# Column-split final accumulation of the last FFN-out product in `pair` (new `ending_in` option and a column range in `mul`)

A Trainium2 kernel in Tile, reviewed for correctness before it was run.

## The reference

~~~python
import math
import jax, jax.numpy as jnp
from jax import lax
import numpy as np
D_MODEL = 2048
BATCH = 1
SEQ = 256
DEPTH = 1
HEAD_DIM = 128
N_MEM = 256
GRID_W = 64
DIL_PAIRS = ((128, 1), (512, 4), (2048, 16))
A_HEADS_PER_GROUP = 2
A_HEADS = A_HEADS_PER_GROUP * len(DIL_PAIRS)
A_BLOCK = 64
B_Q_HEADS = 6
B_KV_HEADS = 2
B_QBLOCK = 128
ROPE_THETA = 10000.0
C_HEADS = 4
N_BRANCH = 3
REL_BUCKETS = 32
REL_MAX_DIST = 1024
D_FF = -(-8 * D_MODEL // (3 * 256)) * 256
EPS = 1e-6
NEG = -1e30
A_W = A_HEADS * HEAD_DIM
A_OUT_W = A_HEADS_PER_GROUP * HEAD_DIM
B_QW = B_Q_HEADS * HEAD_DIM
B_KVW = B_KV_HEADS * HEAD_DIM
C_W = C_HEADS * HEAD_DIM
IN_SPLITS = (A_W, A_W, A_W, B_QW, B_KVW, B_KVW, C_W, N_BRANCH * D_MODEL)
IN_W = sum(IN_SPLITS)
kernel_name = "hybrid_gated_dilated_gqa_mem_encoder"
def rms_norm(x, g):
    xf = x.astype(jnp.float32)
    y = xf * lax.rsqrt(jnp.mean(xf * xf, axis=-1, keepdims=True) + EPS)
    return (y * g.astype(jnp.float32)).astype(x.dtype)
def split_heads(t, h):
    return t.reshape(t.shape[0], t.shape[1], h, HEAD_DIM)
def t5_bucket(rel):
    nb = REL_BUCKETS // 2
    ret = jnp.where(rel > 0, nb, 0)
    n = jnp.abs(rel)
    max_exact = nb // 2
    large = max_exact + (jnp.log(jnp.maximum(n, 1).astype(jnp.float32) / max_exact)
                         / math.log(REL_MAX_DIST / max_exact) * (nb - max_exact)).astype(jnp.int32)
    large = jnp.minimum(large, nb - 1)
    return ret + jnp.where(n < max_exact, n, large)
def dilated_group(q, k, v, bias_tab, window, dil):
    b, s, h, dh = q.shape
    L = s // dil
    radius = window // (2 * dil)
    n = b * dil
    def to_res(t):
        return t.reshape(b, L, dil, h, dh).transpose(0, 2, 1, 3, 4).reshape(n, L, h, dh)
    qr, kr, vr = to_res(q), to_res(k), to_res(v)
    nb = -(-L // A_BLOCK)
    lp = nb * A_BLOCK
    side = -(-radius // A_BLOCK)
    pad = side * A_BLOCK
    wk = (2 * side + 1) * A_BLOCK
    qb = jnp.pad(qr, ((0, 0), (0, lp - L), (0, 0), (0, 0))).reshape(n, nb, A_BLOCK, h, dh)
    def band(t):
        tp = jnp.pad(t, ((0, 0), (pad, lp - L + pad), (0, 0), (0, 0))).reshape(n, nb + 2 * side, A_BLOCK, h, dh)
        return jnp.concatenate([tp[:, i:i + nb] for i in range(2 * side + 1)], axis=2)
    kb, vb = band(kr), band(vr)
    rel = (jnp.arange(wk) - pad)[None, :] - jnp.arange(A_BLOCK)[:, None]
    bias = bias_tab[t5_bucket(rel * dil)].transpose(2, 0, 1).astype(jnp.float32)
    k_pos = jnp.arange(nb)[:, None] * A_BLOCK - pad + jnp.arange(wk)[None, :]
    valid = (jnp.abs(rel) <= radius)[None] & ((k_pos >= 0) & (k_pos < L))[:, None, :]
    sc = jnp.einsum('nbqhd,nbkhd->nbhqk', qb, kb, preferred_element_type=jnp.float32) / math.sqrt(dh)
    sc = jnp.where(valid[None, :, None], sc + bias[None, None], NEG)
    m = jnp.max(sc, axis=-1, keepdims=True)
    p = jnp.exp(sc - m)
    l = jnp.sum(p, axis=-1, keepdims=True)
    o = jnp.einsum('nbhqk,nbkhd->nbqhd', p, vb.astype(jnp.float32))
    o = o / l[..., 0].transpose(0, 1, 3, 2)[..., None]
    lse = (m + jnp.log(l))[..., 0].transpose(0, 1, 3, 2)
    o = o.reshape(n, lp, h, dh)[:, :L]
    lse = lse.reshape(n, lp, h)[:, :L]
    o = o.reshape(b, dil, L, h, dh).transpose(0, 2, 1, 3, 4).reshape(b, s, h, dh)
    lse = lse.reshape(b, dil, L, h).transpose(0, 2, 1, 3).reshape(b, s, h)
    return o, lse
def axial_rope_tables(s):
    rows = s // GRID_W
    r = jnp.repeat(jnp.arange(rows), GRID_W).astype(jnp.float32)
    c = jnp.tile(jnp.arange(GRID_W), rows).astype(jnp.float32)
    nf = HEAD_DIM // 4
    inv = ROPE_THETA ** (-jnp.arange(nf, dtype=jnp.float32) / nf)
    ang = jnp.concatenate([r[:, None] * inv, c[:, None] * inv], axis=-1)
    return jnp.cos(ang), jnp.sin(ang)
def apply_rope(x, cos, sin):
    b, s, h, dh = x.shape
    xf = x.astype(jnp.float32).reshape(b, s, h, dh // 2, 2)
    x0, x1 = xf[..., 0], xf[..., 1]
    c, sn = cos[None, :, None, :], sin[None, :, None, :]
    out = jnp.stack([x0 * c - x1 * sn, x0 * sn + x1 * c], axis=-1)
    return out.reshape(b, s, h, dh).astype(x.dtype)
def gqa_blocks(q, k, v):
    b, s, hq, dh = q.shape
    g = hq // B_KV_HEADS
    nblk = s // B_QBLOCK
    qb = q.reshape(b, nblk, B_QBLOCK, B_KV_HEADS, g, dh).transpose(1, 0, 2, 3, 4, 5)
    def one_block(qq):
        sc = jnp.einsum('bqkgd,bskd->bkgqs', qq, k, preferred_element_type=jnp.float32) / math.sqrt(dh)
        p = jax.nn.softmax(sc, axis=-1)
        return jnp.einsum('bkgqs,bskd->bqkgd', p, v.astype(jnp.float32)).astype(q.dtype)
    o = lax.map(one_block, qb)
    return o.transpose(1, 0, 2, 3, 4, 5).reshape(b, s, hq * dh)
def setup_inputs(seed: int = 0) -> dict:
    key = jax.random.key(seed)
    ks = jax.random.split(key, 24)
    f32 = jnp.float32
    def w(k, shape, fan_in):
        return jax.random.normal(k, shape, f32) * (fan_in ** -0.5)
    def gain(k, shape):
        return 1.0 + 0.05 * jax.random.normal(k, shape, f32)
    Dp = DEPTH
    return {
        "x": jax.random.normal(ks[0], (BATCH, SEQ, D_MODEL), f32),
        "mem": jax.random.normal(ks[1], (BATCH, N_MEM, D_MODEL), f32),
        "rel_bias": 0.5 * jax.random.normal(ks[2], (REL_BUCKETS, A_HEADS), f32),
        "g_mix": gain(ks[3], (Dp, D_MODEL)),
        "w_in": w(ks[4], (Dp, D_MODEL, IN_W), D_MODEL),
        "g_qa": gain(ks[5], (Dp, HEAD_DIM)),
        "g_ka": gain(ks[6], (Dp, HEAD_DIM)),
        "g_qb": gain(ks[7], (Dp, HEAD_DIM)),
        "g_kb": gain(ks[8], (Dp, HEAD_DIM)),
        "g_mem": gain(ks[9], (Dp, D_MODEL)),
        "w_mem_kv": w(ks[10], (Dp, D_MODEL, 2 * C_W), D_MODEL),
        "g_qc": gain(ks[11], (Dp, HEAD_DIM)),
        "g_kc": gain(ks[12], (Dp, HEAD_DIM)),
        "w_br_a": w(ks[13], (Dp, A_OUT_W, D_MODEL), A_OUT_W),
        "w_br_b": w(ks[14], (Dp, B_QW, D_MODEL), B_QW),
        "w_br_c": w(ks[15], (Dp, C_W, D_MODEL), C_W),
        "w_o": w(ks[16], (Dp, D_MODEL, D_MODEL), D_MODEL),
        "g_ffn": gain(ks[17], (Dp, D_MODEL)),
        "w_ffn_in": w(ks[18], (Dp, D_MODEL, 2 * D_FF), D_MODEL),
        "w_ffn_out": w(ks[19], (Dp, D_FF, D_MODEL), D_FF),
    }
def reference(x, mem, rel_bias, g_mix, w_in, g_qa, g_ka, g_qb, g_kb, g_mem, w_mem_kv,
              g_qc, g_kc, w_br_a, w_br_b, w_br_c, w_o, g_ffn, w_ffn_in, w_ffn_out):
    b, s, _ = x.shape
    cos, sin = axial_rope_tables(s)
    offs = np.cumsum((0,) + IN_SPLITS)
    for layer in range(DEPTH):
        h = rms_norm(x, g_mix[layer])
        proj = h @ w_in[layer]
        qa, ka, va, qb, kb, vb, qc, gt = [proj[..., offs[i]:offs[i + 1]] for i in range(len(IN_SPLITS))]
        qa = rms_norm(split_heads(qa, A_HEADS), g_qa[layer])
        ka = rms_norm(split_heads(ka, A_HEADS), g_ka[layer])
        va = split_heads(va, A_HEADS)
        outs, lses = [], []
        for gi, (win, dil) in enumerate(DIL_PAIRS):
            sl = slice(gi * A_HEADS_PER_GROUP, (gi + 1) * A_HEADS_PER_GROUP)
            o, lse = dilated_group(qa[:, :, sl], ka[:, :, sl], va[:, :, sl], rel_bias[:, sl], win, dil)
            outs.append(o)
            lses.append(lse)
        wgt = jax.nn.softmax(jnp.stack(lses), axis=0)
        oa = jnp.sum(wgt[..., None] * jnp.stack(outs), axis=0).reshape(b, s, A_OUT_W).astype(x.dtype)
        qb = apply_rope(rms_norm(split_heads(qb, B_Q_HEADS), g_qb[layer]), cos, sin)
        kb = apply_rope(rms_norm(split_heads(kb, B_KV_HEADS), g_kb[layer]), cos, sin)
        ob = gqa_blocks(qb, kb, split_heads(vb, B_KV_HEADS))
        mkv = rms_norm(mem, g_mem[layer]) @ w_mem_kv[layer]
        kc = rms_norm(split_heads(mkv[..., :C_W], C_HEADS), g_kc[layer])
        vc = split_heads(mkv[..., C_W:], C_HEADS)
        qc = rms_norm(split_heads(qc, C_HEADS), g_qc[layer])
        sc = jnp.einsum('bqhd,bmhd->bhqm', qc, kc, preferred_element_type=jnp.float32) / math.sqrt(HEAD_DIM)
        pc = jax.nn.softmax(sc, axis=-1)
        oc = jnp.einsum('bhqm,bmhd->bqhd', pc, vc.astype(jnp.float32)).reshape(b, s, C_W).astype(x.dtype)
        gates = jax.nn.sigmoid(gt.astype(jnp.float32)).reshape(b, s, N_BRANCH, D_MODEL)
        merged = (gates[:, :, 0] * (oa @ w_br_a[layer]).astype(jnp.float32)
                  + gates[:, :, 1] * (ob @ w_br_b[layer]).astype(jnp.float32)
                  + gates[:, :, 2] * (oc @ w_br_c[layer]).astype(jnp.float32)).astype(x.dtype)
        x = x + merged @ w_o[layer]
        hf = rms_norm(x, g_ffn[layer]) @ w_ffn_in[layer]
        x = x + (jax.nn.silu(hf[..., :D_FF]) * hf[..., D_FF:]) @ w_ffn_out[layer]
    return x
_drawn_inputs = setup_inputs
def setup_inputs(seed=0):
    import zlib
    import numpy as np
    out = dict(_drawn_inputs(seed))
    spreads = {}
    factors = {'g_mix': 6.194,
     'g_qa': 8.0,
     'g_ka': 8.0,
     'g_qb': 8.0,
     'g_kb': 8.0,
     'g_mem': 8.0,
     'g_qc': 8.0,
     'g_kc': 8.0,
     'g_ffn': 8.0}
    for name, (base, spread) in spreads.items():
        noise = np.random.default_rng([zlib.crc32(name.encode()), seed]).standard_normal(out[name].shape)
        drawn = base * np.exp(spread * noise) if base else spread * noise
        out[name] = __import__('jax').numpy.asarray(drawn.astype(out[name].dtype))
    for name, factor in factors.items():
        out[name] = (out[name] * factor).astype(out[name].dtype)
    return out
~~~

## The kernel before

This version passed the check below.

Parts that the change does not touch are left out, as marked.

~~~python
import math
from contextlib import ExitStack
import numpy as np
import concourse.bass as bass
import concourse.tile as tile
from concourse import mybir
from concourse.masks import make_identity
from concourse._compat import with_exitstack
F32 = mybir.dt.float32
F32R = mybir.dt.float32r
I32 = mybir.dt.int32
AF = mybir.ActivationFunctionType
ALU = mybir.AluOpType
AX = mybir.AxisListType
P = 128
S = 256
T = S // P
D = 2048
KT = D // P
HD = 128
DFF = 5632
NC = 512
KF = DFF // P
PK = 2
AHEAD = 4
HEAD_GAINS = ("qa", "ka", "qb", "kb", "qc", "kc")
HEAD_LAG, SM_LAG, EVAC_LAG, PV_LAG = 5, 6, 3, 2
EPS = 1e-6
SCALE = 1.0 / math.sqrt(HD)
NEG = -1e30
A_HEADS, B_HEADS, B_KV, C_HEADS = 6, 6, 2, 4
DILS = ((64, 1), (64, 4), (64, 16))
BUCKETS, MAX_DIST = 32, 1024
GRID_W, THETA = 64, 10000.0
RELS = 2 * S - 1
_OFF = {"qa": 0, "ka": 6, "va": 12, "qb": 18, "kb": 24, "vb": 26, "qc": 28}
SLOTS = [(s[:2], int(s[2])) for s in """
    qc0 qc1 qc2 qc3  kb0 qb0 qb1 qb2  kb1 qb3 qb4 vb0  qb5 vb1 va0 va2
    ka0 ka2 ka4 qa0  qa2 qa4 ka1 ka3  ka5 qa1 qa3 qa5  va4 va1 va3 va5""".split()]
MEM_SLOTS = [("kc", _i) for _i in range(4)] + [("vc", _i) for _i in range(4)]
STEPS_GATE = [
# ... lines 42 to 44 left out
STEPS_O = ("l0 X0 . r0 W0 . P0 Y0 . Q0 .", "Z0 D2 H0 D3 d2 D6 d3 D7 D4 D5", "d6 d7 d4 d5")
STEPS_O2 = ("l0 X0 . r0 W0 . P0 Y0 . Q0 .", "Z0 D2 H0 D3 d2 D4 D5 d3 D6 D7", "d4 d5 d6 d7")
STEPS_FFN0 = ("l0 l1 X0 X1 . r0 W0 . r1 W1 . P0 P1 . Y0 Q0 Q1 Y1", "Z0 Z1 D6 H0 D7 H1 D4 D5", "d6 d7 d4 d5")
STEPS_FFN = ("l0 l1 X0 X1 . r0 W0 r1 W1 P0 P1 . Y0 Y1 . Q0 Q1 .", "Z0 Z1 D4 H0 D5 H1 D6 D7", "d4 d5 d6 d7")
STEPS_LAST = ("l0 l1 X0 X1 . r0 W0 . r1 W1 . P0 P1 . Y0 Q0 Q1 Y1", "Z0 Z1 H0 H1 D4 D5", "d4 d5")
STEPS_LAST2 = ("l0 l1 X0 X1 . r0 W0 r1 W1 P0 P1 . Y0 Q0 Q1 Y1", "Z0 Z1 D4 H0 D5 H1 d4 d5", "")
class InOrder:
# ... lines 52 to 68 left out
    def follow(self, ins):
        if self.on:
            last = self.before.get(ins.ins.engine)
            if last is not None:
                self.tc.add_manual_dep(ins.ins, last, mybir.DependencyInfo(mybir.DependencyClass.NoSync,
# ... lines 74 to 77 left out
def encoder_block(ctx: ExitStack, tc: tile.TileContext, a: dict, out: bass.AP):
    nc = InOrder(tc)
    const = ctx.enter_context(tc.tile_pool(name="const", bufs=1))
    small = ctx.enter_context(tc.tile_pool(name="small", bufs=4))
    wp = ctx.enter_context(tc.tile_pool(name="wp", bufs=4))
    rp = ctx.enter_context(tc.tile_pool(name="rp", bufs=6, side="right"))
    big = ctx.enter_context(tc.tile_pool(name="big", bufs=11, side="right"))
    mid = ctx.enter_context(tc.tile_pool(name="mid", bufs=5, side="right"))
    dram = ctx.enter_context(tc.tile_pool(name="dram", bufs=1, space=bass.MemoryType.DRAM))
    heads = ExitStack()
    early = heads.enter_context(tc.tile_pool(name="early", bufs=1))
    small.tile([P, 16], F32, name="fill", bufs=1)
    psum = ctx.enter_context(tc.tile_pool(name="psum", bufs=4, space=bass.MemoryType.PSUM))
    def s8(shape, name, dt=F32R, pool=None):
        return (pool or big).tile(shape, dt, name=name, tag="s8")
    def s4(shape, name, dt=F32):
        return mid.tile(shape, dt, name=name, tag="s4")
    def bank(name, tag="at"):
        return psum.tile([P, NC], F32, name=name, tag=tag, bufs=2 if tag in ("c1", "tp") else 4)
    def split(hi, lo, src, scale=None):
        if scale is None:
            nc.scalar.activation(hi, src, AF.Copy)
# ... lines 100 to 103 left out
    def root_of(v, shape, to):
        y = small.tile(shape, F32, name="rs_y")
        h = small.tile(shape, I32, name="rs_h")
        nc.follow(nc.vector.tensor_scalar(h, v.bitcast(I32), 1, None, op0=ALU.logical_shift_right))
        nc.follow(nc.vector.tensor_scalar(y.bitcast(I32), h, -1.0, float(0x5F3759DF), op0=ALU.mult, op1=ALU.add))
        for _ in range(3):
            yield 1
            t = small.tile(shape, F32, name="rs_t")
            y2 = small.tile(shape, F32, name="rs_y")
# ... lines 113 to 122 left out
    def row_scale(ss, r):
        v = small.tile([P, T], F32, name="rs_v")
# ... lines 125 to 162 left out
    def load(src, k0, nk, parts=1, between=None):
        place = free.pop(0)
        raw = place[0].tile([P, PK, NC], F32, name=place[1], bufs=1)
        place_of[id(raw)] = raw, place
        c = k0 % PK * NC
        for k in range(0, nk, nk // parts):
            n = nk // parts
            if k and between:
                between(k0 + k)
            nc.sync.dma_start(out=raw[:, k:k + n].rearrange("p k n -> p (k n)"),
                              in_=src[k0 // PK][:, c + k * NC:c + (k + n) * NC])
        return raw
    made = [0]
    def product(src, lhs, nk, head=(), beside={}):
# ... lines 177 to 179 left out
        while k0 < nk:
            n = head[0] if head else min(PK, nk - k0)
            head = head[1:]
            if k0 in beside:
                start(beside[k0])
            lhs(k0)
            raw = load(src, k0, n)
            hi = wp.tile([P, PK, NC], F32R, name="whi", bufs=4)
            lo = wp.tile([P, PK, NC], F32R, name="wlo", bufs=4)
            split(hi[:, :n], lo[:, :n], raw[:, :n])
            release(raw)
            for i in range(n):
                k = k0 + i
                xh, xl = lhs(k)
                for t in range(T):
                    c = slice(t * P, (t + 1) * P)
                    nc.tensor.matmul(ps[t], lhsT=xh[:, c], rhs=hi[:, i], start=(k == 0), stop=False)
                    nc.tensor.matmul(ps[t], lhsT=xh[:, c], rhs=lo[:, i], start=False, stop=False)
                    nc.tensor.matmul(ps[t], lhsT=xl[:, c], rhs=hi[:, i], start=False, stop=(k == nk - 1))
                tick()
            k0 += n
        return ps
    def load_T(src, g, tag):
        tiles = [s8([P, 4, 2, S], tag) for _ in range(KT // 4)]
        raws, fetched, have = {}, set(), set()
        def get(k, fetch=False, n=2):
# ... lines 206 to 208 left out
            if k0 not in raws:
                raws[k0] = early.tile([P, 2, S], F32, name="rawT", bufs=4)
            if not fetched.intersection(ks):
                nc.sync.dma_start(out=raws[k0][:, ks[0] - k0:ks[0] - k0 + n],
                                  in_=src[k0 // 2].rearrange("p (k s) -> p k s", s=S)[:, ks[0] - k0:ks[0] - k0 + n])
            fetched.update(ks)
            if not fetch:
# ... lines 216 to 219 left out
            return tl[:, k % 4, 0], tl[:, k % 4, 1]
        get.tiles = tiles
        return get
    known = set()
    def row_sums(src, r, pace, name):
        ss = small.tile([P, T, 2], F32, name="rss", bufs=1)
        for t in range(T):
            for h in range(2):
                rows = s4([P, D // 2], "rows")
                nc.sync.dma_start(out=rows, in_=src[t * P:(t + 1) * P, h * (D // 2):(h + 1) * (D // 2)])
                yield pace
                nc.scalar.activation(rows, rows, AF.Square, accum_out=ss[:, t, h:h + 1])
        sr = small.tile([P, T], F32, name="ss", bufs=1)
# ... lines 233 to 235 left out
        known.add(name)
    def transposed(src, dst, g=None, lag=1, also=None):
        full = None
        for h in range(2):
# ... lines 240 to 242 left out
            for k in range(2):
                for t in range(T):
                    nc.tensor.transpose(tp[:, k * S + t * P:k * S + (t + 1) * P],
                                        src[t][:, (2 * h + k) * P:(2 * h + k + 1) * P], ident)
            if g is None:
                d = dst(2 * h, 2)
# ... lines 249 to 253 left out
            if also is not None:
                if full is None:
                    full = s4([P, 2, 4, P], "ffull")
                to, of = full[:, :, 2 * h:2 * h + 2], tp.rearrange("p (k t s) -> p k t s", t=T, s=P)
                if g is None:
                    nc.scalar.activation(to, of, AF.Copy)
                else:
                    for k in range(2):
                        nc.scalar.activation(to[:, k], of[:, k], AF.Copy, scale=g(2 * h + k))
        if also is not None:
            token_sums(full, also)
    def token_sums(full, to):
        raw = s4([P, 2, 4, P], "fraw")
        nc.vector.tensor_sub(raw[:, :, :2], full[:, :, :2], full[:, :, 1::2])
        nc.vector.tensor_sub(raw[:, :, 2], raw[:, :, 1], full[:, :, 0])
        nc.vector.tensor_add(raw[:, :, 3], raw[:, :, 2], full[:, :, 2])
        split(to[:, :, 0], to[:, :, 1], raw)
    gT = const.tile([P, 3, KT], F32, name="gT")
    nc.scalar.dma_start(out=gT, in_=a["g_rows"])
    ident = const.tile([P, P], F32, name="ident")
    make_identity(tc.nc, ident)
    idle = bank("idle", "tp")
    for _ in range(8):
        nc.tensor.matmul(idle[:, :P], lhsT=ident, rhs=ident, start=True, stop=True)
    two = const.tile([P, 2], F32, name="two")
    nc.vector.memset(two[:, :1], 1.0)
    nc.scalar.activation(two[:, 1:], two[:, :1], AF.Copy)
    gh = early.tile([P, 6, HD], F32, name="gh")
    rope = early.tile([P, 2, T, HD // 2], F32, name="rope")
    turns = early.tile([P, 2, 2, T, HD], F32, name="turns")
    relb = const.tile([P, A_HEADS], F32, name="relb")
    def constants():
        v = a["g_heads"]
        nc.sync.dma_start(out=gh, in_=bass.AP(tensor=v.tensor, offset=v.offset, ap=[[0, P], [HD, 6], [1, HD]]))
        yield 1
        nc.sync.dma_start(out=rope, in_=a["rope"])
# ... lines 290 to 292 left out
        for i, name in enumerate(("qb", "kb")):
            g = gh[:, HEAD_GAINS.index(name)].rearrange("p (d c) -> p d c", c=2)
            for c in range(2):
                to = [turns[:, i, w].rearrange("p t (d c) -> p t d c", c=2)[:, :, :, c] for w in range(2)]
                of = [g[:, :, k].unsqueeze(1).broadcast_to([P, T, HD // 2]) for k in (c, 1 - c)]
                nc.vector.tensor_mul(to[0], rope[:, 0], of[0])
                nc.vector.scalar_tensor_tensor(to[1], rope[:, 1], 2.0 * c - 1.0, of[1], op0=ALU.mult, op1=ALU.mult)
    def hold(n, steps):
        yield n
        yield from steps
    def fetch(get, pace):
        for k in range(0, KT, 2):
            get(k)
            yield pace
    bias = []
    def biases():
# ... lines 309 to 311 left out
        for g in range(3):
            oneh, ones = s4([P, NC], "oneh"), s4([P, NC], "ones", F32R)
            nc.sync.dma_start(out=oneh[:64], in_=a["onehot"][:, g])
            yield 3
            nc.scalar.activation(ones[:64], oneh[:64], AF.Copy)
            rep = small.tile([P, P], F32, name="rep", bufs=1)
            reps = small.tile([P, 2, P], F32R, name="reps", bufs=1)
            for i in range(2):
                nc.vector.tensor_copy(rep[:64, 64 * i:64 * i + 64],
                                      relb[:64, 2 * g + i:2 * g + i + 1].to_broadcast([64, 64]))
            ps = bank("bias_ps")
            split(reps[:64, 0], reps[:64, 1], rep[:64])
            for i in range(2):
                nc.tensor.matmul(ps, lhsT=reps[:64, i], rhs=ones[:64], start=(i == 0), stop=(i == 1))
            row = s4([P, RELS], "row")
            nc.scalar.activation(row, ps[:, :RELS], AF.Copy)
            flat = dram.tile([P, RELS], F32, name=f"flat{g}")
            nc.sync.dma_start(out=flat, in_=row)
            yield 2
            for i in range(2):
                for h in range(2):
                    nc.sync.dma_start(out=tiles[i][64 * h:64 * h + 64, g],
                                      in_=bass.AP(tensor=flat.tensor,
                                                  offset=flat.offset + 64 * i * RELS + S - 1 - P * (T - 1) - 64 * h,
                                                  ap=[[RELS - 1, 64], [P, T], [1, S]]))
            yield 1
    count, more = [0], []
    def halves(*srcs, each=None):
        count[0] += 1
        pool, n = (more[0], 1) if more and count[0] % 5 == 0 else (wp, 4)
        hi = pool.tile([P, PK, NC], F32R, name="whi", bufs=n)
        lo = pool.tile([P, PK, NC], F32R, name="wlo", bufs=n)
        n = 0
        for v in srcs:
            v = v.unsqueeze(1) if len(v.shape) == 2 else v
            o = slice(n, n + v.shape[1])
            if each:
                low(0)
                each(n)
            nc.follow(nc.scalar.activation(hi[:, o], v, AF.Copy))
            due.append((lo[:, o], v, hi[:, o].bitcast(F32)))
            n += v.shape[1]
        return hi, lo
    due, last_kind = [], [""]
    def low(n):
        while len(due) > n:
            nc.follow(nc.vector.tensor_sub(*due.pop(0)))
    def pair(src, lhs, lists, done, doubles=(), forms=None, operand=None, fresh="", early=False):
        lists = [l.split() for l in lists]
        order = sum(lists, [])
        nd, wholes = len(doubles), {c: sum(o[0] == c for o in order) for c in "dD"}
        left = {"Y": 2 * nd + 2 * wholes["d"], "X": 6 * nd, "V": 2 * nd + 2 * wholes["d"],
                "W": 4 * nd + 2 * wholes["D"], "Q": 2 * wholes["D"]}
        if not early:
            left["X"] += left.pop("V")
        ends = "YV" if early else "YX", "WQ"
        stops = {"X": [left["X"] - n * nd for n in (2, 4, 6)], "W": [left["W"] - 2 * nd]}
        ps, raws, seen, ended = {}, {}, {}, set()
        tags = "at", "c1" if more else "tp"
        def new(b):
            ps[b] = bank("mm" + b, tags[b in "WQ"])
            return ps[b]
        def mul(b, st, hi, lo, lo_last=False):
            first = b not in ps
            to = new(b) if first else ps[b]
            left[b] -= 1
            stop = left[b] == 0 or nd > 0 and left[b] in stops.get(b, ())
            terms = [(st[0], hi), (st[0], lo), (st[1], hi)]
            if lo_last:
                terms[1:] = terms[:0:-1]
            for i, (x, w) in enumerate(terms):
                nc.tensor.matmul(to, lhsT=x, rhs=w, start=first and i == 0, stop=stop and i == 2,
                                 skip_group_check=nd > 0)
        def at(k, t):
            h, l = lhs(k)
            return h[:, t * P:(t + 1) * P], l[:, t * P:(t + 1) * P]
        def ending():
            for c, (a, b) in enumerate(ends):
                if left[a] == left[b] == 0 and c not in ended:
                    ended.add(c)
                    with tc.high_priority():
                        done(c, [ps[a], ps[b]])
        def whole(u, c):
            def ready():
                last_kind[0] = ""
                parts = 2 if operand and u + c == 0 else 1
                if operand and c == 0:
                    operand(2 * u, True, 3 - parts)
                raw = load((src(u, c),), 0, PK, parts, lambda k: operand(k, True, 1))
                if parts == 2:
                    pass
                elif operand and c == 0:
                    operand(2 * u)
                elif operand and 2 * u + 2 < KT:
                    operand(2 * u + 2, True)
                hi, lo = halves(*(raw[:, k] for k in range(PK)) if parts == 2 else (raw,),
                                each=(lambda k: operand(k, False, 1)) if parts == 2 else None)
                release(raw)
                def products():
                    for i in range(2 * T):
                        t, k = (i % T, i // T) if parts == 2 else (i // 2, i % 2)
                        mul(ends[c][t], at(2 * u + k, t), hi[:, k], lo[:, k], parts == 2)
                    ending()
                return products
            return ready
        def begin(m):
            j = doubles[m][0]
            t1 = load((src(j, 1),), 0, PK)
            raws[m] = {"b11": load((src(j, 0),), 0, PK), "t": t1}
            nc.gpsimd.dma_start(out=t1.rearrange("p k n -> p (k n)"), in_=src(j, 0), accum_op=ALU.add)
        def begin2(m):
            j = doubles[m][1]
            raws[m].update({"b22": load((src(j, 1),), 0, PK), "b21": load((src(j, 0),), 0, PK)})
        def wake(b, hi):
            if b in fresh:
                nc.tensor.matmul(ps[b], lhsT=hi[:, 0, :P], rhs=hi[:, 0], start=True, stop=True)
        def phase_end(kind, hi):
            seen[kind] = seen.get(kind, 0) + 1
            if seen[kind] < nd:
                return
            with tc.high_priority():
                if early and kind == "Q":
                    u = s4([P, NC], "u")
                    nc.follow(nc.scalar.activation(u, ps["X"], AF.Copy))
                    nc.follow(nc.vector.tensor_add(ps["V"], ps["V"], u))
                elif kind == "X":
                    new("Y")
                    wake("Y", hi)
                    nc.follow(nc.scalar.activation(ps["Y"], ps["X"], AF.Copy))
                elif kind == "W":
                    raws["m5"] = s4([P, NC], "m5")
                    nc.follow(nc.scalar.activation(raws["m5"], ps["W"], AF.Copy))
                elif kind == "P":
                    nc.follow(nc.vector.tensor_sub(ps["W"], raws["m5"], ps["X"]))
                if kind == "Q":
                    new("Q")
                    wake("Q", hi)
                    nc.follow(nc.vector.tensor_sub(ps["Q"], raws["m5"], ps["X"]))
        def seventh(kind, m):
            of = {"X": "b11", "W": "t", "Y": "b21", "P": "t", "Z": "b22", "Q": "b11", "H": "b21"}[kind]
            bk = {"P": "X", "Q": "X", "H": ends[0][1], "Z": "W"}.get(kind, kind)
            needs = {"Y": "X", "P": "X", "Z": "P", "Q": "P", "H": "Q"}
            def ready():
                r = raws[m]
                raw = r[of]
                if kind in "PQH" and last_kind[0] == {"P": "W", "Q": "X", "H": "Y"}[kind] + str(m):
                    low(0)
                last_kind[0] = kind + str(m)
# ... lines 460 to 463 left out
                elif kind == "H":
                    nc.follow(nc.vector.tensor_add(raw, r["t"], raw))
                hi, lo = halves(raw)
                for n in {"Q": ["b11"], "Z": ["b22"], "H": ["t", "b21"]}.get(kind, ()):
                    release(r.pop(n))
                def products():
                    assert kind not in needs or seen.get(needs[kind], 0) == nd, (kind, seen)
                    assert kind != "Z" or seen["W"] == nd
                    for i in range(2):
                        j, jj = (2 * v + i for v in doubles[m])
                        st = {"X": lambda: at(j, 0), "Y": lambda: at(jj, 0), "H": lambda: at(jj, 1),
                              "W": lambda: forms(m, i, 0), "P": lambda: forms(m, i, 1),
                              "Z": lambda: forms(m, i, 2), "Q": lambda: forms(m, i, 3)}[kind]()
                        mul(bk, st, hi[:, i], lo[:, i])
                    phase_end(kind, hi)
                    ending()
                return products
            return ready
        def step(o):
# ... lines 483 to 489 left out
            return seventh(kind, n)
        return [[step(o) for o in l] for l in lists]
    def run(pairs, ahead):
        nc.on = True
# ... lines 494 to 516 left out
        for products in waiting:
            products()
            tick()
        nc.on = False
    whole_k = lambda n: ("", " ".join(d + str(u) for u in range(n) for d in "dD"), "")
    block_pair = lambda w, n: lambda u, c: w[n + c][u]
    headT, V = {}, {}
    s2 = heads.enter_context(tc.tile_pool(name="s2", bufs=16))
    def take_slots(ps, slots, r, name="x"):
        n = sum(s[0][0] != "v" for s in slots)
        if n:
            y = s4([P, T, 4, HD], "y")
            sq = s4([P, T, 4, HD], "sq")
            ss = small.tile([P, T, 4], F32, name="hss")
            with tc.high_priority():
                for t in range(T):
                    src = ps[t][:, :n * HD].rearrange("p (n d) -> p n d", d=HD)
                    nc.scalar.activation(sq[:, t, :n], src, AF.Square)
                    nc.scalar.activation(y[:, t, :n], src, AF.Copy)
                nc.vector.tensor_reduce(ss[:, :, :n], sq[:, :, :n], axis=AX.X, op=ALU.add)
        if name not in known:
# ... lines 538 to 540 left out
        with tc.high_priority():
            for i in range(n, len(slots)):
                v = s2.tile([P, 2, T, HD], F32R, name="V", tag="s2")
# ... lines 544 to 546 left out
        if n:
            yield EVAC_LAG
            v = small.tile([P, T, 4], F32, name="hv")
            f = small.tile([P, T, 4], F32, name="hf")
# ... lines 551 to 561 left out
            while j < n:
                m = 1
                while j + m < n and slots[j + m][0] == slots[j][0]:
                    m += 1
                if turned:
# ... lines 567 to 582 left out
        if n:
            yield HEAD_LAG
            for j in range(n):
                tp = bank("hT")
                for t in range(T):
                    nc.tensor.transpose(tp[:, t * P:(t + 1) * P], y[:, t, j], ident)
                hT = s2.tile([P, 2, S], F32R, name="headT", tag="s2")
                with tc.high_priority():
                    split(hT[:, 0], hT[:, 1], tp[:, :S])
                headT[slots[j]] = hT
                if j % 2 and j < n - 1:
                    yield 1
        yield 2
        run_jobs()
    def attend(qs, ks, vs, bias, kt):
        g = len(qs)
        pr = s8([P, T, 3, S], "pr", F32)
        mx = small.tile([P, T], F32, name="mx")
# ... lines 601 to 616 left out
        nm = small.tile([P, T], F32, name="nm")
        nc.vector.tensor_scalar(nm, mx, -scale, None, op0=ALU.mult)
        den = small.tile([P, T], F32, name="den")
# ... lines 620 to 623 left out
        inv = small.tile([P, T], F32, name="inv")
# ... lines 625 to 658 left out
    def run_jobs():
        while jobs and all(s in headT for s in jobs[0][0] + jobs[0][1]):
            q, k, v, kt = jobs.pop(0)
            start(attend(q, k, v, bias[kt] if kt < 2 else None, kt))
    scales = const.tile([P, 3, 2, T], F32, name="scales")
# ... lines 664 to 666 left out
    def beginning():
        start(hold(6, row_sums(a["mem"], r_m, 3, "mem")))
        start(hold(10, constants()))
        start(hold(5, fetch(xT, 2)))
        yield pair(block_pair(a["w_mem"], 0), memT, whole_k(KT // 2),
                   lambda c, r: start(take_slots(r, MEM_SLOTS[4 * c:4 * c + 4], r_m, "mem")), operand=memT)
    run(beginning(), 3)
    oT = [s8([P, 4, 2, S], f"oT{i}") for i in range(3)]
# ... lines 675 to 680 left out
    mg = [s8([P, D], f"mg{t}", F32) for t in range(T)]
    form_room = lambda n: [s8([P, 2, 2, 4, P], "forms") for _ in range(n)]
    gforms = []
    def gate_forms():
        yield 4
        gforms.extend(form_room(2))
        for g in range(2):
            full = s4([P, 2, 4, P], "ffull")
            hi, lo = (xT.tiles[g][:, :, i].rearrange("p (h i) s -> p h i s", i=2).bitcast(F32) for i in range(2))
            nc.vector.tensor_add(full.rearrange("p i (h t) s -> p h i (t s)", t=T), hi, lo)
            yield 2
            token_sums(full, gforms[g])
            yield 4
    for j in range(2):
        if j:
            start(gate_forms())
        n0 = j * NC
        gp = product(a["w_gate"][j], xT, KT)
        sg = s4([P, T, NC], "sg")
        for t in range(T):
            nc.scalar.activation(sg[:, t], gp[t], AF.Sigmoid, scale=r_x[:, 0, t:t + 1])
        bp = product(a["w_br"][j][:1], ol, 2)
        for t in range(T):
            nc.vector.tensor_mul(mg[t][:, n0:n0 + NC], bp[t], sg[:, t])
    finish()
    heads.close()
    more.append(ctx.enter_context(tc.tile_pool(name="more", bufs=1)))
    spare.append(ctx.enter_context(tc.tile_pool(name="spare", bufs=1)))
# ... lines 709 to 714 left out
    tail = ctx.enter_context(tc.tile_pool(name="tail", bufs=4))
    both = s8([P, 2, PK, NC], "both", F32, tail)
    free.extend((Part(both[:, i]), f"both{i}") for i in range(2))
    home = lambda n: big if n == 3 else tail
    mT, x1T, x, room = {}, [], [], []
    ss1 = const.tile([P, T, 4], F32, name="ss1")
    by_room = lambda tiles: lambda m, i, f: (tiles()[m][:, i, 0, (f + 1) % 4], tiles()[m][:, i, 1, (f + 1) % 4])
    TWO = (0, 1), (2, 3)
    def merging():
        nth = 0
        for b, (g0, k0, k1) in enumerate(((0, 0, 2), (8, 2, 6), (4, 6, 12))):
            for j in (0, 2) if b else (2,):
                sg, br = {}, {}
                def gates(c, r, j=j, b=b, sg=sg, br=br):
                    sg[c] = s4([P, T, NC], "sg")
                    for t in range(T):
                        nc.scalar.activation(sg[c][:, t], r[t], AF.Sigmoid, scale=r_x[:, 0, t:t + 1])
                    if c in br:
                        merge(c, [br[c][:, t] for t in range(T)], j, b, sg)
                def branch(c, r, j=j, b=b, sg=sg, br=br):
                    if c in sg:
                        return merge(c, r, j, b, sg)
                    br[c] = s4([P, T, NC], "br")
                    for t in range(T):
                        nc.scalar.activation(br[c][:, t], r[t], AF.Copy)
                def merge(c, r, j, b, sg):
                    n0 = (j + c) * NC
                    for t in range(T):
                        nc.vector.tensor_mul(sg[c][:, t] if b else mg[t][:, n0:n0 + NC], r[t], sg[c][:, t])
                    def later():
                        yield 1
                        for t in range(T):
                            m = mg[t][:, n0:n0 + NC]
                            nc.vector.tensor_add(m, m, sg[c][:, t])
                        if b == 2:
                            to = mT[j + c] = s8([P, 2, 4, S], "mT", pool=home(j + c))
                            if j + c == 0:
                                room.extend(form_room(1))
                            yield 4
                            yield from transposed([mg[t][:, n0:n0 + NC] for t in range(T)],
                                                  lambda k, n: (to[:, 0, k:k + n], to[:, 1, k:k + n]),
                                                  lag=2, also=room[0] if j + c == 0 else None)
                    if b:
                        start(urgent(later()))
                front, back, end = pair(block_pair(a["w_gate"], g0 + j), xT, STEPS_GATE[min(nth, 2)], gates, TWO,
                                        by_room(lambda: gforms), early=nth == 0, fresh="Y" if nth < 2 else "")
                n = (k1 - k0) // 2
                of_br = pair(lambda u, c, j=j, k0=k0: a["w_br"][j + c][k0 // PK + u], lambda k, k0=k0: ol(k0 + k),
                             ("", " ".join(o + str(u) for o in ("dD" if nth else "Dd") for u in range(n)), ""), branch)[1]
                yield (front, back + of_br, end) if nth else (front, back, end + of_br)
                nth += 1
    x1l = lambda k: (x1T[k // 4][:, 0, k % 4], x1T[k // 4][:, 1, k % 4])
    def projecting():
# ... lines 768 to 776 left out
        def root():
            yield 4
            ssr = small.tile([P, T], F32, name="ss", bufs=1)
            nc.follow(nc.vector.tensor_reduce(ssr, ss1, axis=AX.X, op=ALU.add))
            yield from row_scale(ssr, r_f)
        for n in (0, 2):
            def add(c, r, n=n):
                xc = [x[t][:, (n + c) * NC:(n + c + 1) * NC] for t in range(T)]
                for t in range(T):
                    nc.vector.tensor_add(xc[t], r[t], xc[t])
                ended.append(n + c)
                last = len(ended) == 4
                def later():
                    yield 1
                    sq = s4([P, T, NC], "sq")
                    for t in range(T):
                        nc.scalar.activation(sq[:, t], xc[t], AF.Square, accum_out=ss1[:, t, n + c:n + c + 1])
                    if last:
                        start(urgent(root()))
                    yield 2
                    if not x1T:
                        x1T.extend(s8([P, 2, 4, S], "x1T") for _ in range(4))
                        room.extend(form_room(3))
                    yield from transposed(xc, lambda k, m: (x1T[n + c][:, 0, k], x1T[n + c][:, 1, k]),
                                          lambda k: gT[:, 2, 4 * (n + c) + k:4 * (n + c) + k + 1], 2,
                                          also=room[2 + n + c] if n == 0 else None)
                start(urgent(later()))
            yield pair(block_pair(a["w_o"], n), mTl, STEPS_O2 if n else STEPS_O, add, TWO[:1], by_room(lambda: room))
    def store(t, o):
        nc.sync.dma_start(out=out[t * P:(t + 1) * P, o], in_=x[t][:, o])
        yield 1
    def feeding():
        for c0, c1 in ((0, 4), (4, 8), (8, KF // 4)):
            hT = {}
            last = c1 == KF // 4
            hTl = lambda k, hT=hT: (hT[k // 4][:, 0, k % 4], hT[k // 4][:, 1, k % 4])
            for n in range(c0, c1):
                av = []
                def hidden(c, v, av=av, n=n - c0, hT=hT):
                    if c == 1:
                        av.append(s4([P, T, NC], "av"))
                        for t in range(T):
                            nc.scalar.activation(av[0][:, t], v[t], AF.Silu, scale=r_f[:, 0, t:t + 1])
                        return
                    for t in range(T):
                        nc.vector.tensor_mul(av[0][:, t], av[0][:, t], v[t])
                    def later():
                        tl = hT[n] = s8([P, 2, 4, S], "hT", pool=home(n))
                        yield 3
                        yield from transposed([av[0][:, t] for t in range(T)],
                                              lambda k, m: (tl[:, 0, k:k + m], tl[:, 1, k:k + m]), lag=2,
                                              also=room[n] if n < 2 else None)
                    start(urgent(later()))
                yield pair(lambda u, c, n=n: a["w_ffn"][n][2 * u + 1 - c], x1l, STEPS_FFN if n else STEPS_FFN0, hidden,
                           TWO, by_room(lambda: room[2:]))
            pairs = (STEPS_LAST, STEPS_LAST2) if last else (STEPS_FFN, STEPS_FFN)
            for n in (0, 2):
                def output(c, r, n=n, last=last):
                    final = last and n == 2 and c == 0
                    w = NC // 2 if final else NC
                    for t in range(T):
                        for h in range(NC // w):
                            o = slice((n + c) * NC + h * w, (n + c) * NC + (h + 1) * w)
                            nc.vector.scalar_tensor_tensor(x[t][:, o], r[t][:, h * w:(h + 1) * w],
                                                           r_f[:, 0, t:t + 1], x[t][:, o],
                                                           op0=ALU.mult, op1=ALU.add)
                            if last:
                                start(hold(1 if n else 4, store(t, o)))
                yield pair(lambda u, c, n=n, c0=c0: a["w_ffn_out"][n + c][2 * c0 + u], hTl, pairs[n // 2], output,
                           TWO, by_room(lambda: room))
    def everything():
        for stage in (merging, projecting, feeding):
            yield from stage()
    run(everything(), 4)
    finish()
def _bucket(rel):
    nb = BUCKETS // 2
    n = abs(rel)
    me = nb // 2
    if n < me:
        b = n
    else:
        b = min(nb - 1, me + int(math.log(n / me) / math.log(MAX_DIST / me) * (nb - me)))
    return b + (nb if rel > 0 else 0)
def _onehot():
    m = np.zeros((64, 3, NC), np.float32)
    for g, (radius, dil) in enumerate(DILS):
        for i in range(RELS):
            rel = i - (S - 1)
            ok = rel % dil == 0 and abs(rel // dil) <= radius
            m[_bucket(rel) if ok else BUCKETS, g, i] = 1.0
    return m
def _rope():
    rows = S // GRID_W
    r = np.repeat(np.arange(rows), GRID_W).astype(np.float32)
    c = np.tile(np.arange(GRID_W), rows).astype(np.float32)
    nf = HD // 4
    inv = (np.float64(THETA) ** (-np.arange(nf, dtype=np.float32) / np.float32(nf)).astype(np.float64)).astype(np.float32)
    ang = np.concatenate([r[:, None] * inv, c[:, None] * inv], -1).astype(np.float64)
    t = np.stack([np.cos(ang), np.sin(ang)]).astype(np.float32)
    return t.reshape(2, T, P, HD // 2).transpose(2, 0, 1, 3)
def _blocks(w):
    k, n = w.shape
    return w.reshape(k // P // PK, PK, P, n // NC, NC).transpose(3, 0, 2, 1, 4).reshape(n // NC, -1, P, PK * NC)
def _pairs(v, w):
    return np.stack([v, w], 2).reshape(v.shape[0], -1, *v.shape[2:])
def _layout(i):
    w_in = i["w_in"][0]
    cols = np.concatenate([np.arange(P) + P * (_OFF[n] + j) for n, j in SLOTS])
    by_k = lambda v: v[0].reshape(KT, P).T
    toks = lambda v: v[0].T.reshape(KT // 2, 2, P, S).transpose(0, 2, 1, 3).reshape(KT // 2, P, 2 * S)
    f = i["w_ffn_in"][0]
    d = {
# ... lines 890 to 892 left out
        "rel_bias": i["rel_bias"],
        "w_qkv": _blocks(w_in[:, cols]), "w_gate": _blocks(w_in[:, 32 * P:]),
        "w_mem": _blocks(i["w_mem_kv"][0]),
        "w_br": _blocks(np.concatenate([i["w_br_a"][0], i["w_br_c"][0], i["w_br_b"][0]])),
# ... lines 897 to 902 left out
def kernel(**inputs):
    import concourse.bacc as _bacc
    from concourse.bass_utils import run_bass_kernel_spmd as _run
    inputs = {n: np.asarray(v) for n, v in inputs.items()}
    nc = _bacc.Bacc("TRN2", target_bir_lowering=False, num_devices=1, dynamic_dma_scratch_size=4096)
    arrays, aps = {}, {}
    for name, v in _layout(inputs).items():
        v = np.ascontiguousarray(v)
        arrays[f"in_{name}"] = v
        aps[name] = nc.dram_tensor(f"in_{name}", v.shape, mybir.dt.from_np(v.dtype), kind="ExternalInput").ap()
    out = nc.dram_tensor("out_0", (S, D), F32, kind="ExternalOutput").ap()
# ... lines 914 to 918 left out
~~~

## The change

The last pair of the kernel ends with the whole-block products `d4 d5`, and the stores wait for them. The change lets the second token tile's final products run in two 256-column halves, all terms of the left half first and then those of the right half. This matches the two half-width evacuations that `output` already makes when `final` is set. `mul` gains a `cols` range and counts a product as done only when its right half is issued. `ending_in=2` switches this on for the last pair alone.

~~~diff
--- before.py
+++ after.py
@@ -355,9 +355,9 @@
     due, last_kind = [], [""]
     def low(n):
         while len(due) > n:
             nc.follow(nc.vector.tensor_sub(*due.pop(0)))
-    def pair(src, lhs, lists, done, doubles=(), forms=None, operand=None, fresh="", early=False):
+    def pair(src, lhs, lists, done, doubles=(), forms=None, operand=None, fresh="", early=False, ending_in=0):
         lists = [l.split() for l in lists]
         order = sum(lists, [])
         nd, wholes = len(doubles), {c: sum(o[0] == c for o in order) for c in "dD"}
         left = {"Y": 2 * nd + 2 * wholes["d"], "X": 6 * nd, "V": 2 * nd + 2 * wholes["d"],
@@ -370,18 +370,18 @@
         tags = "at", "c1" if more else "tp"
         def new(b):
             ps[b] = bank("mm" + b, tags[b in "WQ"])
             return ps[b]
-        def mul(b, st, hi, lo, lo_last=False):
+        def mul(b, st, hi, lo, lo_last=False, cols=slice(0, NC)):
             first = b not in ps
             to = new(b) if first else ps[b]
-            left[b] -= 1
-            stop = left[b] == 0 or nd > 0 and left[b] in stops.get(b, ())
+            left[b] -= cols.stop == NC
+            stop = left[b] - (cols.stop < NC) == 0 or nd > 0 and left[b] in stops.get(b, ())
             terms = [(st[0], hi), (st[0], lo), (st[1], hi)]
             if lo_last:
                 terms[1:] = terms[:0:-1]
             for i, (x, w) in enumerate(terms):
-                nc.tensor.matmul(to, lhsT=x, rhs=w, start=first and i == 0, stop=stop and i == 2,
+                nc.tensor.matmul(to[:, cols], lhsT=x, rhs=w[:, cols], start=first and i == 0, stop=stop and i == 2,
                                  skip_group_check=nd > 0)
         def at(k, t):
             h, l = lhs(k)
             return h[:, t * P:(t + 1) * P], l[:, t * P:(t + 1) * P]
@@ -409,9 +409,15 @@
                 release(raw)
                 def products():
                     for i in range(2 * T):
                         t, k = (i % T, i // T) if parts == 2 else (i // 2, i % 2)
+                        if ending_in and t == T - 1 and left[ends[c][t]] <= 2 and c == 0:
+                            continue
                         mul(ends[c][t], at(2 * u + k, t), hi[:, k], lo[:, k], parts == 2)
+                    b = ends[0][1]
+                    for i in range(left[b] * ending_in if c == 0 and left[b] <= 2 else 0):
+                        o = slice(i // 2 * NC // 2, (i // 2 + 1) * NC // 2)
+                        mul(b, at(2 * u + i % 2, 1), hi[:, i % 2], lo[:, i % 2], cols=o)
                     ending()
                 return products
             return ready
         def begin(m):
@@ -842,9 +848,9 @@
                                                            op0=ALU.mult, op1=ALU.add)
                             if last:
                                 start(hold(1 if n else 4, store(t, o)))
                 yield pair(lambda u, c, n=n, c0=c0: a["w_ffn_out"][n + c][2 * c0 + u], hTl, pairs[n // 2], output,
-                           TWO, by_room(lambda: room))
+                           TWO, by_room(lambda: room), ending_in=2 * (last and n == 2))
     def everything():
         for stage in (merging, projecting, feeding):
             yield from stage()
     run(everything(), 4)
~~~

## The check

The check is the build for the chip, then a run in the instruction-level simulator with its race detector on. The run must end, and the outputs must be finite and agree with the reference within bounds. The ways it can end:

A. it passes
B. a data race: two accesses to the same memory (SBUF, PSUM or DRAM) that nothing orders, a PSUM bank conflict among them
C. a semaphore race: a wait that different increments can meet, or an increment or clear that is not ordered with a wait and can change what the wait sees
D. deadlock or hang: instructions wait on each other for ever, whether the build finds the cycle, the simulator stops, or the run times out
E. NaN or inf turns up in an output or on the way
F. wrong values: finite, but they differ from the reference by more than the check allows
G. a read of memory that was never written or still holds another tile's data, or an access out of bounds
H. the build refuses the kernel: no space, an operand or instruction that the hardware rules do not allow, or a check of the builder such as low-precision accumulation
I. the chip stops the program with an error

## The review, before the run

**Least trusted: the two `left[b] <= 2` tests in `whole.products`.** The skip is tested inside the loop and the replacement loop after it, and the counter moves between them.

Counts for the only pair with `ending_in=2` (`STEPS_LAST2`):
- `nd=2` and `wholes = {d:2, D:2}`. `early` is false, so V is folded into X: `left["X"] = 12 + 8 = 20`. `ends[0]` is `"YX"`.
- X0 X1 take 4 (16 left), P0 P1 take 4 (12), Q0 Q1 take 4 (8). H0 H1 go to `ends[0][1]`, which is X, and take 4 (4 left).
- The list ends `H1 d4 d5`, so `d4` starts with `left["X"] == 4` and `left["Y"] == 4`.

Trip `d4` (u=4, c=0; `operand` is None, so `parts=1`):
- i=0,1 go to Y, leaving Y at 2.
- i=2 has t=1. `4 <= 2` is false, so it multiplies and leaves 3. For i=3, `3 <= 2` is false, so it multiplies and leaves 2.
- The new loop then evaluates `left[b] * ending_in if c == 0 and left[b] <= 2`. `left["X"]` is now 2, so it runs 4 trips on `d4`'s own operands: `at(2 * u + i % 2, 1)` with u=4 and `hi`, `lo` of block 4.
- X is already in `ps`, so `start` is False. By the Trainium skill's PSUM page, a matmul without the first flag adds where the written bit is set. Block 4 is therefore added a second time over all 512 columns.
- The two right-half trips take `left["X"]` to 0. `ending()` does not fire because Y still has 2.

Trip `d5` (u=5):
- Y takes its two products and reaches 0.
- For t=1, `left["X"] = 0 <= 2`, so both products hit `continue`.
- The trailing range is `0 * 2 = 0`, so nothing replaces them.
- `ending()` sees both counters at 0 and calls `done(0, ...)`.

X thus holds block 4 twice and block 5 not at all. `output` adds it to `x[1][:, 1024:1536]`, that is, output rows 128–255 and columns 1024–1535. A K range of 256 out of 5632 is dropped and another of 256 is counted twice. That error is about sqrt(512/5632) ≈ 0.3 of the FFN term's spread there. The FFN term is large with `g_ffn` scaled by 8, so no rounding allowance covers this. Everything stays finite.

Checked and found safe:
- **Termination:** counters still reach zero and both `done` calls fire. No semaphore is written by hand.
- **Slice arithmetic:** `i // 2 * NC // 2` gives 0, 0, 256, 256, and the ends are 256, 256, 512, 512. All lie inside one bank.
- **Stop flags:** the left half never gets a stop. These matmuls pass `skip_group_check=nd > 0`, which is true here. The same PSUM page reports no observable effect of the last flag, so the read should stand.
- **Other pairs:** with `ending_in=0` the trailing range is 0 and no product is skipped. The default `cols=slice(0, NC)` makes `left[b] -= True` and leaves the old stop test unchanged.
- **`early` pairs:** `ends[0][1]` is V, which is still a key of `left`.
- **PSUM collision:** the half-width reads in `output` are emitted after every X matmul in program order. Tile orders accesses to the same bank, so DVE does not read while PE writes.
- **SBUF lifetime:** the extra matmuls read `hi` and `lo` of the current trip inside its own `products`, before those tiles can rotate. `hTl(8..11)` and x were already live.
- **Unwritten memory:** X is fully written before the half-column adds, and block 5's halves are still read for Y.
- **Operands:** [128, 256] float32r moving slices and a matching [128, 256] output are ordinary shapes.

Correct code would decide once, before the loop, whether this is the last `d` block.

Chances: A 4%, B 2%, C 0.5%, D 1%, E 0.5%, F 88%, G 1%, H 2.5%, I 0.5%.

Forecast: F.

## The result

The version gave wrong values.

~~~text
output 0 (1, 256, 2048): relative error 1.065e-01 (under 2e-2 is asked for); farthest at (0, 186, 1124): -51.094696044921875 for 13.389603614807129
~~~

## The repair

A later version passed the same check. Against the failing version:

~~~diff
--- before.py
+++ after.py
@@ -350,19 +350,19 @@
                 each(n)
             nc.follow(nc.scalar.activation(hi[:, o], v, AF.Copy))
             due.append((lo[:, o], v, hi[:, o].bitcast(F32)))
             n += v.shape[1]
         return hi, lo
     due, last_kind = [], [""]
     def low(n):
         while len(due) > n:
             nc.follow(nc.vector.tensor_sub(*due.pop(0)))
-    def pair(src, lhs, lists, done, doubles=(), forms=None, operand=None, fresh="", early=False, ending_in=0):
+    def pair(src, lhs, lists, done, doubles=(), forms=None, operand=None, fresh="", early=False, by_halves=False):
         lists = [l.split() for l in lists]
         order = sum(lists, [])
         nd, wholes = len(doubles), {c: sum(o[0] == c for o in order) for c in "dD"}
         left = {"Y": 2 * nd + 2 * wholes["d"], "X": 6 * nd, "V": 2 * nd + 2 * wholes["d"],
                 "W": 4 * nd + 2 * wholes["D"], "Q": 2 * wholes["D"]}
         if not early:
             left["X"] += left.pop("V")
         ends = "YV" if early else "YX", "WQ"
         stops = {"X": [left["X"] - n * nd for n in (2, 4, 6)], "W": [left["W"] - 2 * nd]}
@@ -402,27 +402,27 @@
                     pass
                 elif operand and c == 0:
                     operand(2 * u)
                 elif operand and 2 * u + 2 < KT:
                     operand(2 * u + 2, True)
                 hi, lo = halves(*(raw[:, k] for k in range(PK)) if parts == 2 else (raw,),
                                 each=(lambda k: operand(k, False, 1)) if parts == 2 else None)
                 release(raw)
                 def products():
+                    halved = by_halves and c == 0 and left[ends[0][1]] == 2
                     for i in range(2 * T):
                         t, k = (i % T, i // T) if parts == 2 else (i // 2, i % 2)
-                        if ending_in and t == T - 1 and left[ends[c][t]] <= 2 and c == 0:
-                            continue
-                        mul(ends[c][t], at(2 * u + k, t), hi[:, k], lo[:, k], parts == 2)
-                    b = ends[0][1]
-                    for i in range(left[b] * ending_in if c == 0 and left[b] <= 2 else 0):
-                        o = slice(i // 2 * NC // 2, (i // 2 + 1) * NC // 2)
-                        mul(b, at(2 * u + i % 2, 1), hi[:, i % 2], lo[:, i % 2], cols=o)
+                        st = at(2 * u + k, t)
+                        if not (halved and t):
+                            mul(ends[c][t], st, hi[:, k], lo[:, k], parts == 2)
+                    for i in range(4 * halved):
+                        st, k = at(2 * u + i % 2, 1), i % 2
+                        mul(ends[0][1], st, hi[:, k], lo[:, k], cols=slice(i // 2 * NC // 2, (i // 2 + 1) * NC // 2))
                     ending()
                 return products
             return ready
         def begin(m):
             j = doubles[m][0]
             t1 = load((src(j, 1),), 0, PK)
             raws[m] = {"b11": load((src(j, 0),), 0, PK), "t": t1}
             nc.gpsimd.dma_start(out=t1.rearrange("p k n -> p (k n)"), in_=src(j, 0), accum_op=ALU.add)
         def begin2(m):
@@ -843,19 +843,19 @@
                     for t in range(T):
                         for h in range(NC // w):
                             o = slice((n + c) * NC + h * w, (n + c) * NC + (h + 1) * w)
                             nc.vector.scalar_tensor_tensor(x[t][:, o], r[t][:, h * w:(h + 1) * w],
                                                            r_f[:, 0, t:t + 1], x[t][:, o],
                                                            op0=ALU.mult, op1=ALU.add)
                             if last:
                                 start(hold(1 if n else 4, store(t, o)))
                 yield pair(lambda u, c, n=n, c0=c0: a["w_ffn_out"][n + c][2 * c0 + u], hTl, pairs[n // 2], output,
-                           TWO, by_room(lambda: room), ending_in=2 * (last and n == 2))
+                           TWO, by_room(lambda: room), by_halves=last and n == 2)
     def everything():
         for stage in (merging, projecting, feeding):
             yield from stage()
     run(everything(), 4)
     finish()
 def _bucket(rel):
     nb = BUCKETS // 2
     n = abs(rel)
     me = nb // 2
~~~

## Why

**The fault.** `whole.products` asks the same question of `left` twice, in two places, while `mul` changes `left` in between:

`if ending_in and t == T - 1 and left[ends[c][t]] <= 2 and c == 0:`

`for i in range(left[b] * ending_in if c == 0 and left[b] <= 2 else 0):`

The first line decides what to skip, and the second decides what to issue instead. Only the last pair (`last and n == 2`) has `ending_in=2`. It uses `STEPS_LAST2`, with `nd=2` and two `d` wholes.

`left["X"]` starts at 6·2 + 8 = 20. The X, P, Q and H steps take four each, so 4 remain when `d4` arrives. Y also has 4.

- **`d4`:** Y takes two products. At t=1 the skip test reads 4, then 3, so both full-width X products are issued and `left["X"]` becomes 2. The second loop now sees `2 <= 2`, makes 2·2 = 4 trips with block 4's operands, and takes `left["X"]` to 0.
- **`d5`:** Y takes its last two. At t=1 the test reads `0 <= 2`, so both X products are skipped. The second loop has 0·2 = 0 trips.

`ending()` then finds both counters at 0 and evacuates as usual. Bank X holds block 4 twice and block 5 not at all. With `2 * c0 + u` and `c0 = 8`, these are row blocks 20 and 21 of `w_ffn_out`. Rows 5120–5375 are counted twice and rows 5376–5631 are dropped.

**The message.** X is token tile 1 of column block `n + c = 2`, that is, rows 128–255 and columns 1024–1535. The farthest point, (186, 1124), lies inside.

The error is one block of 256 minus another, so its spread is about sqrt(512/5632) ≈ 0.302 of the FFN term's. The wrong region is 128·512 of 256·2048 elements, one eighth. If the check divides norms and the FFN term dominates the output, this gives 0.302 · sqrt(1/8) ≈ 0.1066. The tool reports 1.065e-01.

**The repair.** The cure is one decision, taken before any product of the trip:

`halved = by_halves and c == 0 and left[ends[0][1]] == 2`

Both the skip, `if not (halved and t):`, and the replacement, `for i in range(4 * halved):`, obey it. At `d4` the counter is 4, so `halved` is false and all four products run full width. At `d5` it is 2, so the two t=1 products are replaced by four half-width ones on block 5. Blocks 4 and 5 each enter X once, and the later version passed the check. This removes the cause rather than hiding it.

Several edits carry no weight:
- The rename to `by_halves` and the fixed 4 do not matter, since the faulty loop also made 4 trips when it ran.
- Moving `at(...)` into `st` does not change which products run.
- Writing `== 2` in place of `<= 2` does not matter once the value is taken at entry, where it is 4 and then 2. Left in the old positions, `== 2` would still let `d4` run the extra loop (not run).

`mul`, with its `cols` argument and its half-column counting, is the same in both versions, so it was not at fault. The left half still never gets a stop flag in the repaired version, and that version passed.

**Not settled.** The output is shown at one point only, so the exact extent of the wrong region is traced from the code. The definition of the relative error is not shown.

## On a chip

Yes, the output would be wrong on a chip too, and nothing in this fault raises an error: the instruction stream itself contains block 4's products into X twice and lacks block 5's. This rests on the code and on the Trainium skill's PSUM page, which says a matmul without the first flag adds where the written bit is set; no chip run is shown.

## The review in hindsight

The review was right in cause and in letter. The step that decided it was following `left["X"]` with numbers through both closing trips, to "`left["X"]` is now 2, so it runs 4 trips on `d4`'s own operands" and then "`left["X"] = 0 <= 2`, so both products hit `continue`". It placed the damage in rows 128–255 and columns 1024–1535, where the tool's farthest point lies.

It also saw that both counters still reach zero, so `ending()` fires and that column block is still evacuated and stored. Its estimate of 0.3 is for the wrong region alone. Spread over the whole output, that region being one eighth, it becomes about 0.107, close to the reported 1.065e-01.

The lines it marked safe in `mul`, the slices and the missing left-half stop stood unchanged in the version that passed.

## What to carry to other kernels

When a special case replaces part of a loop's work, look at where the skip and the replacement each read their condition. If a counter changes between the two reads, take the decision once before the loop. Trace the counter through the last two trips, not only the last. Counters that end at zero show at most that the number of counted products is right, not that each operand was used once.
